# A change to a kernel

A Trainium2 kernel in raw Bass. Each change is traced through the code before it is run; then its result is given, and at the end why.

## The inputs

From the reference program:

~~~python
D_MODEL = 1024
BATCH = 1
SEQ = 2048
DEPTH = 1
DEC_BATCH = 8
DEC_SEQ = 8
PAST_LEN = 16384
PAGE_SIZE = 128
PLE_DIM = 256
MIX_WIDTH = D_MODEL
POOL_WIDTH = MIX_WIDTH // 2
POOL_WINDOWS = (2, 4, 8, 16)
POOL_GROUPS = len(POOL_WINDOWS)
POOL_GROUP_DIM = POOL_WIDTH // POOL_GROUPS
POOL_BUF = max(POOL_WINDOWS) - 1
GLA_VDIM = MIX_WIDTH - POOL_WIDTH
GLA_HEADS = 4
GLA_HEAD_V = GLA_VDIM // GLA_HEADS
GLA_KDIM = GLA_VDIM // 2
GLA_HEAD_K = GLA_KDIM // GLA_HEADS
GLA_GATE_RANK = 16
GLA_GATE_NORMALIZER = 16.0
GLA_CHUNK = 64
D_FF = 2816
CONV_W = 3
CONV_BUF = CONV_W - 1
EPS = 1e-6
SPLIT_IDX = (
    POOL_WIDTH,
    POOL_WIDTH + GLA_KDIM,
    POOL_WIDTH + 2 * GLA_KDIM,
    POOL_WIDTH + 2 * GLA_KDIM + GLA_VDIM,
    POOL_WIDTH + 2 * GLA_KDIM + GLA_VDIM + GLA_GATE_RANK,
)
IN_PROJ_DIM = SPLIT_IDX[-1] + GLA_VDIM
kernel_name = "pool_gla_hybrid_decode_step"
_drawn_inputs = setup_inputs
def setup_inputs(seed: int = 0) -> dict:
    key = jax.random.key(seed)
    ks = list(jax.random.split(key, 32))
    ctr = [0]
    def nrm(shape, scale):
        kk = ks[ctr[0]]
        ctr[0] += 1
        return jax.random.normal(kk, shape, jnp.float32) * scale
    def gain(shape):
        return 1.0 + nrm(shape, 0.02)
    Ld = (DEPTH,)
    return {
        "x_prompt": nrm((BATCH, SEQ, D_MODEL), 1.0),
        "x_sample": nrm((DEC_BATCH, DEC_SEQ, D_MODEL), 1.0),
        "state_pool": nrm(Ld + (DEC_BATCH, POOL_BUF, POOL_WIDTH), 1.0),
        "state_gla": nrm(Ld + (DEC_BATCH, GLA_HEADS, GLA_HEAD_K, GLA_HEAD_V), 1.0),
        "state_conv": nrm(Ld + (DEC_BATCH, CONV_BUF, D_FF), 1.0),
        "p_prompt": nrm(Ld + (BATCH, SEQ, PLE_DIM), 1.0),
        "p_sample": nrm(Ld + (DEC_BATCH, DEC_SEQ, PLE_DIM), 1.0),
        "g_pre_mix": gain(Ld + (D_MODEL,)),
        "w_in": nrm(Ld + (D_MODEL, IN_PROJ_DIM), D_MODEL ** -0.5),
        "w_gk2": nrm(Ld + (GLA_GATE_RANK, GLA_KDIM), GLA_GATE_RANK ** -0.5),
        "b_gk2": nrm(Ld + (GLA_KDIM,), 0.02),
        "w_pool": nrm(Ld + (POOL_GROUPS, POOL_GROUP_DIM, POOL_GROUP_DIM), POOL_GROUP_DIM ** -0.5),
        "pool_scale": gain(Ld + (POOL_WIDTH,)),
        "gla_norm": gain(Ld + (GLA_HEAD_V,)),
        "w_o": nrm(Ld + (MIX_WIDTH, D_MODEL), MIX_WIDTH ** -0.5),
        "g_post_mix": gain(Ld + (D_MODEL,)),
        "g_pre_ffn": gain(Ld + (D_MODEL,)),
        "w_up": nrm(Ld + (D_MODEL, 2 * D_FF), D_MODEL ** -0.5),
        "w_conv": nrm(Ld + (CONV_W, D_FF), CONV_W ** -0.5),
        "b_conv": nrm(Ld + (D_FF,), 0.02),
        "w_down": nrm(Ld + (D_FF, D_MODEL), D_FF ** -0.5),
        "g_post_ffn": gain(Ld + (D_MODEL,)),
        "w_ple": nrm(Ld + (PLE_DIM, D_MODEL), PLE_DIM ** -0.5),
        "w_ple_gate": nrm(Ld + (D_MODEL, D_MODEL), D_MODEL ** -0.5),
    }
def setup_inputs(seed=0):
    import zlib
    import numpy as np
    out = dict(_drawn_inputs(seed))
    spreads = {}
    factors = {'b_gk2': 6.265,
     'pool_scale': 4.401,
     'gla_norm': 6.177,
     'g_post_mix': 3.602,
     'g_pre_ffn': 2.809,
     'b_conv': 5.246,
     'g_post_ffn': 4.94}
    for name, (base, spread) in spreads.items():
        noise = np.random.default_rng([zlib.crc32(name.encode()), seed]).standard_normal(out[name].shape)
        drawn = base * np.exp(spread * noise) if base else spread * noise
        out[name] = __import__('jax').numpy.asarray(drawn.astype(out[name].dtype))
    for name, factor in factors.items():
        out[name] = (out[name] * factor).astype(out[name].dtype)
    return out
~~~

## The kernel

This version passes the check below. Parts that the changes do not touch are left out, as marked.

~~~python
from contextlib import ExitStack
import itertools
import concourse.bass as bass
from concourse import mybir
F32 = mybir.dt.float32
F32R = mybir.dt.float32r
U8 = mybir.dt.uint8
ALU = mybir.AluOpType
ACT = mybir.ActivationFunctionType
P = 128
D = 1024
KD = D // P
SEQ, NSEQ, SLEN = 2048, 8, 8
NS = NSEQ * SLEN
POOLW, POOLG, HIST = 512, 4, 15
WINDOWS = (2, 4, 8, 16)
HEADS, KDIM, VDIM = 4, 64, 128
RANK = 16
FF = 2816
NF = FF // P
PLE = 256
EPS = 1e-6
LN_EXP = "natural_log_exp_and_others"
GATE_NORM = 16.0
LEVELS = (64, 32, 16, 8, 4, 2, 1)
TILES = ((0, 256, NS), (256, 384, 0), (640, 384, 0), (1024, 384, 0), (1408, 384, 0), (1792, 256, 0))
NT = len(TILES)
LAST = NT - 1
TM = 384
CM = TM // P
ZM = 16 + 256 + 24 * NSEQ
GM = 2 + TM
W_IN_UNITS = ([768, 896] + [512, 640] + [None] * 4 + [P * j for j in range(4)] + [1552 + P * j for j in range(4)])
V_COL = 1024
GLOW_COL = 1536
# ... lines 36 to 42 stand in the diff
BUILT = 1 + 9 + 3 + 3 + 4 * len(LEVELS) + 3 + (1 + 1) + 5 + (1 + HEADS) + (1 + 2 * HEADS) + (1 + 3) + (1 + 7) + (1 + 15)
C_GAINS, C_TAPS, C_BCONV, C_SCALE, C_BGK, C_GHEAD = 0, 32, 104, 128, 136, 144
C_GK, C_GLOW, C_POOL, C_ALL = 152, 408, 664, 1176
def chunks(t):
    return TILES[t][1] // P
def pieces(t):
    return chunks(t) + (TILES[t][2] > 0)
def plan():
    units, outs, ticks = [], [], []
    def ple(t, s):
        units.append((t, "ple", s))
        for m in range(4 * s, 4 * s + 4):
            outs.append((t, "ple", m))
            ticks.append((t, "ple", m))
    def full(t, kind, m):
        for table in (units, outs, ticks):
            table.append((t, kind, m))
    for t in range(NT):
        for s in range(16):
            if 4 <= s < 8:
                units.append((t, "in", s))
                if s < 7:
                    ticks.append((t, "in", s))
                else:
                    for c in range(pieces(t)):
                        outs.append((t, "v", c))
                        ticks.append((t, "v", c))
            else:
# ... lines 71 to 83 stand in the diff
        for m in range(3 * KD):
            units.append((t, "down", m))
            ticks.append((t, "down", m))
            if m % 3 == 0:
                outs.append((t, "down", m // 3))
    for s in range(2):
        ple(LAST, s)
    for m in range(KD):
        full(LAST, "gate", m)
    return units, outs, ticks
def made_again(unit):
    t, kind, m = unit
    return t == LAST and (kind == "in" and m % 2 == 1 or kind == "gate" and m >= 3)
UNITS, OUTS, TICKS = plan()
KEPT_NO = {unit[1:]: j for j, unit in enumerate(unit for unit in UNITS if unit[0] == 0 and unit[1] in ("in", "gate", "o"))}
KEEP_LO = [unit[0] == 0 and unit[1:] in KEPT_NO for unit in UNITS]
FOLDED = [unit[0] == 0 and unit[1] == "o" for unit in UNITS]
LOADS_BOTH = [unit[0] > 0 and unit[1] == "o" for unit in UNITS]
NATIVE = [unit[0] == LAST and unit[1] == "gate" and unit[2] < 2 for unit in UNITS]
LOADS_LO = [unit[0] > 0 and unit[1:] in KEPT_NO and not made_again(unit) and not native
            for unit, native in zip(UNITS, NATIVE)]
HIS_MADE = list(itertools.accumulate(not native and not both for native, both in zip(NATIVE, LOADS_BOTH)))
LOS_MADE = list(itertools.accumulate(not loaded and not native for loaded, native in zip(LOADS_LO, NATIVE)))
UNIT_NO = {name: n for n, name in enumerate(UNITS)}
OUT_NO = {name: n for n, name in enumerate(OUTS)}
TICK_NO = {name: n for n, name in enumerate(TICKS)}
class Signal:
    def __init__(self, sem, counts, step=1):
        self.sem, self.step, self.seen = sem, step, 0
        self.first = [sum(counts[:t]) for t in range(len(counts) + 1)]
    def did(self, instruction, t, j=0):
        assert self.seen == self.first[t] + j, (self.seen, self.first, t, j)
        self.seen += 1
        instruction.then_inc(self.sem, self.step)
    def did_two(self, instruction, t, j):
        assert self.seen == self.first[t] + j, (self.seen, self.first, t, j)
        self.seen += 2
        instruction.then_inc(self.sem, 2 * self.step)
    def at(self, t, j=0):
        assert t >= 0
        return self.sem, (self.first[t] + j + 1) * self.step
class Chain:
    def __init__(self, sem):
        self.sem, self.n = sem, 0
    def did(self, instruction):
        self.n += 1
        instruction.then_inc(self.sem, 1)
    def now(self):
        return self.sem, self.n
def hybrid_layer(nc, x_feat, p_feat, z_feat, g_feat, state_gla, packed,
# ... lines 134 to 136 left out
    with ctx:
# ... lines 138 to 144 left out
        def at(name, shape, offset, dtype=F32):
            return nc.alloc_sbuf_tensor_at(name, shape, dtype, offset=offset)
# ... lines 147 to 174 left out
        edge = own("edge", [P, POOLG, 16])
        z_past = own("z_past", [P, POOLG, 16])
        g_past = own("g_past", [P, 2, NF])
        g_state = own("g_state", [P, NSEQ, 2, NF])
        g_tail = own("g_tail", [P, NSEQ, 2, NF])
        S = own("S", [P, 4, 2, P])
        gains = const[:, C_GAINS:C_GAINS + 32].rearrange("p (m k) -> p m k", k=KD)
        taps = const[:, C_TAPS:C_TAPS + 3 * NF].rearrange("p (m k) -> p m k", k=NF)
        bias_conv = const[:, C_BCONV:C_BCONV + NF]
        scale_pool = const[:, C_SCALE:C_SCALE + POOLG]
        bias_gk = const[:, C_BGK:C_BGK + 2]
        gain_head = const[:, C_GHEAD:C_GHEAD + 1]
        w_gk = const[:, C_GK:C_GK + 2 * P]
        w_glow = const[:, C_GLOW:C_GLOW + KD * 32].rearrange("p (k c) -> p k c", c=32)
        w_pool = const[:, C_POOL:C_POOL + POOLG * P].rearrange("p (g c) -> p g c", c=P)
        slot_at = [region(KD * P) for _ in range(SLOTS)]
        stage = [at(f"stage{s}", [P, KD, P], slot_at[s]) for s in range(SLOTS)]
        w_lo = [at(f"w_lo{s}", [P, KD, P], slot_at[s], F32R) for s in range(SLOTS)]
        hi_at = [region(KD * P) for _ in range(SLOTS)]
        w_hi = [at(f"w_hi{s}", [P, KD, P], hi_at[s], F32R) for s in range(SLOTS)]
        w_whole = [at(f"w_whole{s}", [P, KD, P], hi_at[s]) for s in range(SLOTS)]
        xr_at = [region(KD * TM) for _ in range(2)]
        xr = [at(f"xr{n}", [P, KD, TM], xr_at[n]) for n in range(2)]
        S_s = at("S_s", [P, NSEQ, 2, P], xr_at[1])
        h_both_at = region(2 * KD * TM)
        h_at = h_both_at + 4 * KD * TM
        h_both = at("h_both", [P, 2, KD, TM], h_both_at, F32R)
        h_hi, h_lo = h_both[:, 0, :, :], h_both[:, 1, :, :]
        h_full = at("h_full", [P, KD, TM], h_at)
        y_at = region(2 * NF * TM)
        y_both = at("y_both", [P, 2, NF, TM], y_at, F32R)
        y_hi, y_lo = y_both[:, 0, :, :], y_both[:, 1, :, :]
        mixer = Space(y_at, 2 * NF * TM)
        xg_at = mixer.next
        xg_hi = mixer.put("xg_hi", [P, KD, TM], F32R)
        xg_lo = mixer.put("xg_lo", [P, KD, TM], F32R)
        kT = mixer.put("kT", [P, 2, TM])
        qT = mixer.put("qT", [P, 2, TM])
        out_at = mixer.next
        outT = mixer.put("outT", [P, HEADS, TM])
        ogT = mixer.put("ogT", [P, HEADS, TM])
        opnd_at = mixer.next
        opnd = [mixer.put(f"opnd{n}", [P, 2, TM]) for n in range(2)]
        queries = [mixer.put(f"queries{n}", [P, 2, CM * 64]) for n in range(2)]
        A_at = mixer.next
        A = mixer.put("A", [P, 2, 2 * CM, P])
        out_sq = at("out_sq", [P, HEADS, TM], A_at)
        v_at = mixer.next
        v_tok = mixer.put("v_tok", [P, CM, HEADS * P])
        kd_at = mixer.next
        kd_tok = mixer.put("kd_tok", [P, CM, 2, P])
# ... lines 226 to 232 stand in the diff
        first = Space(xg_at, 2 * KD * TM)
        kd_m = first.put("kd_m", [NS, NSEQ, 2 * P])
        z_in = first.put("z_in", [P, NSEQ * HIST * POOLG])
        z_state = first.put("z_state", [P, NSEQ * HIST * POOLG])
        A_s = first.put("A_s", [NS, 2, 2, NS])
        down_at = region(KD * TM)
        ffn_out = at("ffn_out", [P, KD, TM], down_at)
        mixed = at("mixed", [P, KD, TM], down_at)
        conv = Space(down_at, KD * TM)
        gx = [conv.put(f"gx{n}", [P, GM]) for n in range(2)]
        cg = [conv.put(f"cg{n}", [P, TM]) for n in range(2)]
        yf = [conv.put(f"yf{n}", [P, TM]) for n in range(2)]
        y_out_at = region(KD * TM)
        y_out = at("y_out", [P, KD, TM], y_out_at)
        gate_first = Space(y_out_at, KD * TM)
        glow_s = gate_first.put("glow_s", [P, TM])
        gk_log = gate_first.put("gk_log", [P, 2, TM])
        gk_min = gate_first.put("gk_min", [P, 2, TM])
        in_y = Space(y_out_at, KD * TM)
        Z = in_y.put("Z", [P, POOLG, ZM])
        in_y.next = y_out_at + 4 * (KD - 2) * TM
        p_in = in_y.put("p_in", [P, 2, TM])
        norm_at = region(4 * TM)
        norm = Space(norm_at, 4 * TM)
        sq_x = norm.put("sq_x", [P, 2, TM])
        total_x = norm.put("total_x", [P, TM])
        rms_x = norm.put("rms_x", [P, TM])
        gap = [at(f"gap{n}", [P, 2, TM], norm_at + 4 * 2 * TM * n) for n in range(2)]
        rms_heads = at("rms_heads", [P, TM], norm_at)
        rms_rows = at("rms_rows", [P, TM], norm_at, F32R)
        rms_high = at("rms_high", [P, TM], norm_at + 4 * TM, F32R)
        sq_at = region(2 * TM)
        sq = at("sq", [P, 2, TM], sq_at)
        win_spare = at("win_spare", [P, ZM], sq_at)
        x_high, x_low = (at(f"x_half{n}", [P, TM], norm_at + 4 * TM * n, F32R) for n in range(2))
        ones_r = own("ones_r", [P, P], F32R)
        qk = own("qk", [P, 2, TM])
        opnd += [own(f"opnd{n}", [P, 2, TM]) for n in (2, 3)]
        queries += [own(f"queries{n}", [P, 2, CM * 64]) for n in (2, 3)]
        total = own("total", [P, TM])
        rms = own("rms", [P, TM])
        cum = own("cum", [P, 2, TM])
        p_at = region(4 * TM)
        p_hi = at("p_hi", [P, 2, TM], p_at, F32R)
        p_lo = at("p_lo", [P, 2, TM], p_at + 4 * 2 * TM, F32R)
        rms_up = at("rms_up", [P, TM], p_at)
        G = [ctx.enter_context(nc.psum_tensor(f"G{n}", [P, 512], F32)) for n in range(GBANKS)]
        X = [ctx.enter_context(nc.psum_tensor(f"X{n}", [P, 512], F32)) for n in range(8 - GBANKS)]
        def sem(name):
# ... lines 282 to 318 left out
        pool_hi_made, pool_lo_made = signal("pool_hi_made", POOLG), signal("pool_lo_made", POOLG)
        head_hi_made, head_lo_made = signal("head_hi_made", HEADS), signal("head_lo_made", HEADS)
        windows_made, z_saved = signal("windows_made", POOLG), signal("z_saved")
        u_made = signal("u_made", POOLG)
        o_squared, o_added, o_summed, o_rooted = signal("o_squared", KD), signal("o_added", KD - 1), signal("o_summed"), signal("o_rooted")
        mixed_made, x_mixed = signal("mixed_made", KD), signal("x_mixed", KD)
        f_hi_made, f_lo_made = signal("f_hi_made", KD), signal("f_lo_made", KD)
        f_squared, f_added, f_summed, f_rooted = signal("f_squared", KD), signal("f_added", [0] + [KD - 1] * LAST), signal("f_summed", [0] + [1] * LAST), signal("f_rooted")
        first_f_taken = sem("first_f_taken")
        past_put, past_saved = signal("past_put", NF), signal("past_saved", NF)
        tap2_made, tap1_made, tap0_made = signal("tap2_made", NF), signal("tap1_made", NF), signal("tap0_made", NF)
        gelu_made, gelu_scaled = signal("gelu_made", NF), signal("gelu_scaled", NF)
        y_hi_made, y_lo_made = signal("y_hi_made", NF), signal("y_lo_made", NF)
        up_copied, up_gated = signal("up_copied", [0] * LAST + [NF]), signal("up_gated", [0] * LAST + [NF])
        d_copied = signal("d_copied", [0] * LAST + [KD])
        d_squared, d_added, d_summed, d_rooted = signal("d_squared", KD), signal("d_added", KD - 1), signal("d_summed"), signal("d_rooted")
        ffn_made = signal("ffn_made", KD)
        x_done = signal("x_done", KD)
        xg_hi_made, xg_lo_made = signal("xg_hi_made", KD), signal("xg_lo_made", KD)
        p_hi_made, p_lo_made = signal("p_hi_made"), signal("p_lo_made")
        gated, y_added = signal("gated", KD), signal("y_added", KD)
        def width(t):
            return TILES[t][1] + TILES[t][2]
        def prompt(t):
            return TILES[t][1]
        def small(t):
            return TILES[t][2]
        def cols(c):
            return slice(P * c, P * c + P)
        def head_rows(b):
            return slice(64 * b, 64 * b + 64)
        def exact(ap):
            return ap.bitcast(F32)
        def level_view(ap, h, t, side):
            w = width(t) if h <= 4 else prompt(t)
            v = ap[:, :, 0:w].rearrange("p d (n w) -> p d n w", w=2 * h)
            return v[:, :, :, h * side:h * side + h]
        def of_samples(ap, t):
            return ap[:, 16 + prompt(t):16 + prompt(t) + 24 * NSEQ].rearrange("p (s t) -> p s t", t=24)
        def of_tile(ap, t, parts):
            begin = P * parts * sum(width(u) for u in range(t))
            return ap[begin:begin + P * parts * width(t)].rearrange("(p k c) -> p k c", p=P, k=parts)
        def state_no(t, c):
            return (sum(per_chunk[:t]) + c) % 4
        def out_bank(name):
            n = OUT_NO[name]
            return n % GBANKS, n // GBANKS
        def evacuated(name):
            bank, before = out_bank(name)
            return emptied[bank], before + 1
        def level_whole(ap, h, t):
            w = width(t) if h <= 4 else prompt(t)
            return ap[:, :, 0:w].rearrange("p d (n w) -> p d n w", w=2 * h)
        def fold_bank(n):
            return 2 if UNITS[n][2] < 3 else 4
# ... lines 374 to 380 stand in the diff
            return kept[n % SLOTS], 16 * sum(KEEP_LO[k] + FOLDED[k] for k in range(n % SLOTS, n + 1, SLOTS))
        def tick(name):
            return ticks, TICK_NO[name] + 1
        def end_tick(unit):
            t, kind, m = unit
            if (kind, m) == ("in", 7):
                return tick((t, "v", pieces(t) - 1))
            return tick((t, "ple", 4 * m + 3)) if kind == "ple" else tick(unit)
        def parts_of(unit):
            return DOWN_PARTS[unit[2] % 3][1] if unit[1] == "down" else KD
        block = ctx.enter_context(nc.Block())
        @block.sync
        def _(sp):
            keep_next = [0]
            def source(unit):
                t, kind, m = unit
                if kind == "down":
                    first_k, parts = DOWN_PARTS[m % 3]
                    return w_down_units[m // 3, :, first_k:first_k + parts, :]
                return {"in": w_in_units, "o": w_o_units, "up": w_up_units, "ple": w_ple_units,
                        "gate": w_gate_units}[kind][m]
            def keep_los(n):
                for k in range(keep_next[0], n + 1):
                    if FOLDED[k]:
                        sp.wait_ge(hi_made, HIS_MADE[k])
                        sp.dma_start(kept_hi[UNITS[k][2]], exact(w_hi[k % SLOTS][:, :, :])).then_inc(kept[k % SLOTS], 16)
                    if KEEP_LO[k]:
                        sp.wait_ge(lo_made, LOS_MADE[k])
                        sp.dma_start(kept_lo[KEPT_NO[UNITS[k][1:]]], exact(w_lo[k % SLOTS][:, :, :])).then_inc(
                            kept[k % SLOTS], 16)
                keep_next[0] = n + 1
            def load_unit(n):
                unit = UNITS[n]
                if n >= SLOTS:
                    keep_los(n - SLOTS + 1)
                    sp.wait_ge(*end_tick(UNITS[n - SLOTS]))
                    if KEEP_LO[n - SLOTS]:
                        sp.wait_ge(*keeping(n - SLOTS))
                if LOADS_BOTH[n]:
                    s = n % SLOTS
                    sp.dma_start(exact(w_hi[s][:, :, :]), kept_hi[unit[2]]).then_inc(landed[s], 16)
                    sp.dma_start(exact(w_lo[s][:, :, :]), kept_lo[KEPT_NO[unit[1:]]]).then_inc(landed[s], 16)
                    return
                if LOADS_LO[n]:
                    s = n % SLOTS
                    sp.dma_start(w_whole[s][:, :, :], source(unit)).then_inc(landed[s], 16)
                    sp.dma_start(exact(w_lo[s][:, :, :]), kept_lo[KEPT_NO[unit[1:]]]).then_inc(landed[s], 16)
                    return
                dst = stage[n % SLOTS][:, 0:parts_of(unit), :]
                if unit[1] == "ple":
# ... lines 431 to 502 left out
        def _(pool):
# ... lines 504 to 554 left out
            for t in range(NT):
# ... lines 556 to 563 left out
                if small(t):
# ... lines 565 to 567 left out
                    zi = z_in[:, :].rearrange("p (s t g) -> p g s t", s=NSEQ, g=POOLG)
                    for g in range(POOLG):
# ... lines 570 to 588 left out
                if small(t):
                    tail = Z[:, :, 16 + np_:].rearrange("p g (s t) -> p s t g", t=24)
                    for s in range(NSEQ):
                        last = pool.tensor_copy(z_state[:, 60 * s:60 * s + 60].rearrange("p (t g) -> p t g", g=POOLG),
# ... lines 593 to 615 left out
        def _(act):
# ... lines 617 to 622 left out
            def one_hi(n):
                if n < len(UNITS) and FOLDED[n]:
                    s = n % SLOTS
                    act.wait_ge(*landing(n))
                    act.activation(w_hi[s][:, POOLG:KD, :], stage[s][:, POOLG:KD, :], ACT.Copy)
                    act.wait_ge(folds_made, UNITS[n][2] + 1)
                    act.activation(w_hi[s][:, 0:POOLG, :].rearrange("p k c -> p (k c)"), X[fold_bank(n)][:, :],
# ... lines 630 to 749 left out
            def pool_split(t, g):
                act.wait_ge(*u_made.at(t, g))
                act.wait_ge(*tick((t, "in", 15)))
                last = act.activation(h_hi[:, g, 0:prompt(t)], win[g][:, 16:16 + prompt(t)], ACT.Copy)
                if small(t):
                    last = act.activation(h_hi[:, g, prompt(t):width(t)].rearrange("p (s t) -> p s t", t=SLEN),
                                          of_samples(win[g], t)[:, :, 16:24], ACT.Copy)
                pool_hi_made.did(last, t, g)
# ... lines 758 to 785 left out
                act.wait_ge(*evacuated((t, "up", 2 * f)))
                act.wait_ge(*past_put.at(t, f))
                if f >= 2:
                    act.wait_ge(*y_ready(t, f - 2))
                last = act.activation(c[:, 0:np_], x[:, 2:2 + np_], ACT.Identity, scale=tap, bias=bias)
                if small(t):
                    xs = x[:, 2 + np_:2 + np_ + 10 * NSEQ].rearrange("p (s t) -> p s t", t=10)
                    last = act.activation(c[:, np_:w].rearrange("p (s t) -> p s t", t=SLEN), xs[:, :, 2:10],
                                          ACT.Identity, scale=tap, bias=bias)
                tap2_made.did(last, t, f)
                if f == 0:
                    act.preload_act_table(ACT.Gelu_apprx_tanh)
                act.wait_ge(*tap0_made.at(t, f))
                gelu_made.did(act.activation(c[:, 0:w], c[:, 0:w], ACT.Gelu_apprx_tanh), t, f)
            def y_split(t, f):
                act.wait_ge(*y_ready(t, f))
                if t == 0 and f == 0:
                    act.wait_ge(others_stored, 16)
                    act.wait_ge(small_summed, NSEQ)
                y_hi_made.did(act.activation(y_hi[:, f, 0:width(t)], yf[f % 2][:, 0:width(t)], ACT.Copy), t, f)
            def evacuate_down(t, m):
                b, _n = out_bank((t, "down", m))
                act.wait_ge(*tick((t, "down", 3 * m + 2)))
                if m == 0:
                    act.wait_ge(*past_saved.at(t, NF - 1))
                    act.wait_ge(*y_lo_made.at(t, NF - 1))
                if t == LAST:
                    d_copied.did(act.activation(ffn_out[:, m, 0:width(t)], G[b][:, 0:width(t)], ACT.Copy), t, m)
                    return
                square(G[b], sq, total, t, m, d_squared, d_added)
                act.activation(ffn_out[:, m, 0:width(t)], G[b][:, 0:width(t)], ACT.Copy).then_inc(emptied[b], 1)
            def square_joined(m):
                act.wait_ge(*evacuated((LAST, "down", m)))
                square(ffn_out[:, m, :], sq, total, LAST, m, d_squared, d_added)
            def copy_up(f):
                b, _n = out_bank((LAST, "up", 2 * f + 1))
                act.wait_ge(*tick((LAST, "up", 2 * f + 1)))
                if f >= 2:
                    act.wait_ge(*y_lo_made.at(LAST, f - 2))
                up_copied.did(act.activation(yf[f % 2][:, 0:width(LAST)], G[b][:, 0:width(LAST)], ACT.Copy), LAST, f)
            def root_d(t):
                act.wait_ge(*d_summed.at(t))
                d_rooted.did(root(rms, X[4], t), t)
            def x_split(t, m):
                act.wait_ge(*x_done.at(t, m))
                xg_hi_made.did(act.activation(xg_hi[:, m, 0:width(t)], xr[t % 2][:, m, 0:width(t)], ACT.Copy), t, m)
            def p_split(t):
                act.wait_ge(*p_loaded.at(t))
                act.wait_ge(*y_ready(t, NF - 1))
                p_hi_made.did(act.activation(p_hi[:, :, 0:width(t)], p_in[:, :, 0:width(t)], ACT.Copy), t)
# ... lines 836 to 842 stand in the diff
                b, _n = out_bank((t, "gate", m))
                act.wait_ge(*tick((t, "gate", m)))
                if m >= 2:
                    act.wait_ge(*y_added.at(t, m - 2))
                act.activation(sig[:, m % 2, 0:width(t)], G[b][:, 0:width(t)], ACT.Sigmoid).then_inc(emptied[b], 1)
            def finish(n):
                t, kind, m = UNITS[n]
                if kind == "in":
                    evacuate_in(t, m)
                elif kind == "o":
                    evacuate_o(t, m)
                elif kind == "gate":
                    evacuate_gate(t, m)
                elif kind == "up" and t == LAST and m % 2:
                    copy_up(m // 2)
                elif kind == "down" and m % 3 == 2:
                    evacuate_down(t, m // 3)
            act.preload_act_table_set(LN_EXP)
            for m in range(KD):
                square_x(0, m)
            act.wait_ge(built, 4)
            root_x(0)
            make_hi(0)
            for m in range(KD):
                h_split(0, m)
                if m == 1:
                    make_hi(1)
            make_hi(2)
            copy_glow(0)
# ... lines 872 to 878 stand in the diff
                rounds_last = kind == "ple" or (kind, m) == ("gate", 0) and t < LAST or (kind, m, t) == ("o", 0, 0)
                if not rounds_last:
                    make_hi(n + 2)
                if kind == "in":
                    if t == 0 and m == 1:
                        decay_gate(0)
                    if m == 1 and t:
                        root_d(t - 1)
                        p_split(t - 1)
                    if 3 <= m <= 9:
                        decay(t, m - 3)
                    if 3 <= m <= 10 and t:
                        x_split(t - 1, m - 3)
                    if m == 10:
                        decay_chunks(t)
                    if m == 12:
                        copy_kd(t)
                    if m in (14, 15):
                        copy_out(t, m - 14)
                    if m == 15 and small(t):
                        square_out(t)
                if (kind, m) == ("ple", 0) and t < LAST or (kind, m, t) == ("o", 0, 0):
                    u = t + 1 if kind == "ple" else 0
                    if chunks(u) == 3:
                        copy_out(u, 2)
                    if kind == "ple":
                        evacuate_ple(t, 0)
                    if small(u):
                        copy_small_out(u)
                        square_small_out(u)
                    else:
                        square_out(u)
                    if kind == "ple":
                        evacuate_ple(t, 1)
                    act.preload_act_table_set(LN_EXP)
                    if kind == "ple":
                        evacuate_ple(t, 2)
# ... lines 916 to 927 stand in the diff
                    pool_split(0, 0)
                    pool_split(0, 1)
                    root_heads(0)
                    pool_split(0, 2)
                    pool_split(0, 3)
                    for h in range(HEADS):
                        head_split(0, h)
                if kind == "o" and t and m == 0:
                    act.preload_act_table_set(LN_EXP)
                if (kind, m) == ("ple", 1) and t < LAST:
                    evacuate_ple(t, 4)
                    evacuate_ple(t, 5)
# ... lines 940 to 947 stand in the diff
                    f = m // 2
                    if m == 0:
                        if t == 0:
                            root_o(t)
                            make_hi(n + 3)
                            for k in range(KD):
                                f_split(t, k)
                                first_square(xr[0][:, k, :], sq, total, k, f_squared, first_f_taken)
                        else:
                            act.preload_act_table_set(LN_EXP)
                        root_f(t)
                    if m % 2:
                        conv_gelu(t, f)
                    elif m:
                        y_split(t, f - 1)
                if t == LAST and kind == "down" and m % 3 == 1 and m > 1:
                    square_joined(m // 3 - 1)
                if (t, kind, m) == (LAST, "ple", 0):
                    square_joined(KD - 1)
                if kind == "down":
                    if m == 0:
                        y_split(t, NF - 1)
                        act.preload_act_table_set(LN_EXP)
                    if t < LAST:
                        if 1 <= m <= KD:
                            square_x(t + 1, m - 1)
                        if m == 9:
                            high_of_x(t + 1)
                        if m == 10:
                            root_x(t + 1)
                        if m in (12, 13):
                            for k in range(4 * m - 48, 4 * m - 44):
                                h_split(t + 1, k)
                        if m == 13:
                            copy_glow(t + 1)
                        if m == 14:
                            decay_gate(t + 1)
                    elif m == 2:
                        p_split(t)
                if t == LAST and kind == "ple":
                    for q in range(4 * m, 4 * m + 4):
                        if q % 4 == 2:
                            make_hi(n + 2)
                        evacuate_ple(t, q)
                    if m == 0:
                        root_d(t)
                    else:
                        for k in range(KD):
                            x_split(t, k)
# ... lines 997 to 1000 left out
        def _(dve):
# ... lines 1002 to 1010 left out
            def one_lo(n):
                if n < len(UNITS) and FOLDED[n]:
                    s = n % SLOTS
                    dve.wait_ge(hi_made, HIS_MADE[n])
                    dve.tensor_tensor(w_lo[s][:, POOLG:KD, :], stage[s][:, POOLG:KD, :], exact(w_hi[s][:, POOLG:KD, :]),
                                      ALU.subtract)
                    dve.tensor_tensor(w_lo[s][:, 0:POOLG, :].rearrange("p k c -> p (k c)"), X[fold_bank(n)][:, :],
                                      exact(w_hi[s][:, 0:POOLG, :]).rearrange("p k c -> p (k c)"),
# ... lines 1019 to 1197 left out
            def scale_pool_rows():
                dve.wait_ge(tables_loaded, 16)
                dve.tensor_tensor(w_pool, w_pool, scale_pool.unsqueeze(2).broadcast_to([P, POOLG, P]),
# ... lines 1201 to 1341 left out
            def gate(t, m):
                w = width(t)
                x = sig[:, m % 2, 0:w]
                dve.wait_ge(*evacuated((t, "gate", m)))
                gated.did(dve.tensor_tensor(x, x, ple_block(t, m)[:, 0:w], ALU.mult), t, m)
                dve.wait_ge(*gated.at(t, m))
                if m == 0:
                    dve.wait_ge(*z_saved.at(min(t + 1, LAST)))
                y_added.did(dve.tensor_tensor(y_out[:, m, 0:w], x, xr[t % 2][:, m, 0:w], ALU.add), t, m)
# ... lines 1351 to 1354 left out
            for m in range(1, KD + 1):
                if m < KD:
                    norm_x(0, m)
                if m in (1, 3):
                    make_lo(m // 2)
                h_rest(0, m - 1)
            for n, (t, kind, m) in enumerate(UNITS):
                make_lo(n + 1)
                if kind == "in":
                    if t == 0 and m == 1:
                        make_lo(n + 2)
                        dve.wait_ge(built, BUILT)
                        least_gate(0)
                        sum_gate(0)
                        scale_pool_rows()
                    if m == 0 and t:
                        add_d(t - 1, KD - 1)
                    if m == 2 and t:
                        p_rest(t - 1)
                    if m == 4:
                        make_qk(t)
                    if 4 <= m <= 10:
                        make_operand(t, m - 4)
                    if m == 6:
                        take_diag(t)
                    for level in {6: (0,), 7: (1,), 8: (2,), 9: (3,), 10: (4, 5), 11: (6,)}.get(m, ()):
                        take_scores(t, level)
                    if 3 <= m <= 9:
                        make_gap(t, m - 3)
                    if 1 <= m <= 8 and t:
                        norm_ffn(t - 1, m - 1)
                        add_ffn(t - 1, m - 1)
                    if m == 10:
                        chunk_gap(t)
                    if m == 11:
                        decayed_kq(t)
                    if m == 13:
                        if small(t):
                            mask_kd()
                        for c in range(chunks(t)):
                            next_state(t, c)
                    if m in (14, 15):
                        make_u(t, 2 * m - 28)
                        make_u(t, 2 * m - 27)
                    if m in (12, 14, 15) and t:
                        for k in {12: (0, 1, 2, 3), 14: (4, 5), 15: (6, 7)}[m]:
                            x_rest(t - 1, k)
                if (kind, m) == ("gate", 0) and t < LAST or (kind, m, t) == ("o", 0, 0):
                    u = t + 1 if kind == "gate" else 0
# ... lines 1404 to 1410 stand in the diff
                    scale_head(u, 0)
                    for h in range(1, HEADS):
# ... lines 1413 to 1424 stand in the diff
                        next_small_state(m - 1)
                if (kind, m) == ("ple", 1) and t < LAST:
                    add_o(t + 1, KD - 1)
# ... lines 1428 to 1437 stand in the diff
                    if m == 0:
                        if t:
                            gate(t - 1, KD - 1)
                        else:
                            add_o(t, KD - 1)
                            make_lo(n + 2)
                            for k in range(KD + 1):
                                if k < KD:
                                    norm_mixed(t, k)
                                    add_mixed(t, k)
                                if k:
                                    f_rest(t, k - 1)
                            make_lo(n + 3)
                    if t == 0 and m in (6, 10, 14, 18):
                        next_small_state(3 + (m - 2) // 4)
                    if m % 2:
                        gate_scale(t, f)
                        if f:
                            y_rest(t, f - 1)
                        add_taps(t, f)
                    elif m:
                        gate_up(t, f - 1)
                if kind == "down":
                    if m == 0:
                        gate_up(t, NF - 1)
                    if m == 1:
                        y_rest(t, NF - 1)
                    if t == LAST:
                        if m % 3 == 0 and m:
                            join_down(t, m // 3 - 1)
                        if m % 3 == 1 and m >= 6:
                            add_d(t, m // 3 - 1)
                    elif m % 3 == 0 and m >= 6:
                        add_d(t, m // 3 - 1)
                    if t < LAST:
                        if 2 <= m <= KD:
                            add_x(t + 1, m - 1)
                        if m == 9:
                            low_of_x(t + 1)
                        if m in (11, 12):
                            for k in range(4 * m - 44, 4 * m - 40):
                                norm_x(t + 1, k)
                        if m == 14:
                            least_gate(t + 1)
                            h_rest(t + 1, 0)
                            h_rest(t + 1, 1)
                        if m == 15:
                            sum_gate(t + 1)
                        if m in (16, 17, 18):
# ... lines 1487 to 1490 left out
                if t == LAST and kind == "ple":
# ... lines 1492 to 1505 left out
                if t == LAST and kind == "gate" and m:
                    gate(t, m - 1)
            gate(LAST, KD - 1)
        @block.tensor
        def _(pe):
# ... lines 1511 to 1673 left out
            def fold(n):
# ... lines 1675 to 1678 left out
                for g in range(POOLG):
# ... lines 1680 to 1753 left out
            def mix_lo_made(t, k):
                return pool_lo_made.at(t, k) if k < POOLG else head_lo_made.at(t, k - POOLG)
# ... lines 1756 to 1810 left out
            def ple_out(n, q):
# ... lines 1812 to 1816 left out
                ps = open_bank((t, "ple", 4 * half + q))
# ... lines 1818 to 1847 left out
            for n, (t, kind, m) in enumerate(UNITS):
# ... lines 1849 to 1874 left out
                elif kind == "ple":
# ... lines 1876 to 1883 left out
                elif kind == "gate":
# ... lines 1885 to 1921 left out
_OUTS = [(D * (SEQ + NS),), (P, POOLG, 16), (1, 1, HEADS, KDIM, VDIM), (P, 2, NF),
         (P, NSEQ * HIST * POOLG), (1, NSEQ, HEADS, KDIM, VDIM), (P, NSEQ, 2, NF)]
def kernel(**inputs):
# ... lines 1925 to 1972 left out
    for g in range(POOLG):
# ... lines 1974 to 1993 left out
~~~

## The check

Each version is built for the chip and then run in the instruction-level simulator with its race detector on. The run must end, and the outputs must be finite and agree with the reference within bounds. A version can fail by a data race, a semaphore race, a deadlock, NaN or inf, wrong values, a read of memory that it has not written, or a refusal by the build. The simulator fills memory that was never written with NaN and refuses most reads of bytes that still belong to an earlier tile. The race detector takes semaphore waits and drains, with what follows from them, as order. Queue order serves between TensorE's matmuls and transposes, except in the row-tile case below; on another engine it does not order a compute instruction's write after an earlier compute instruction's read, whatever the distance. It also counts as data races, when nothing orders them, two engines on one PSUM bank and 32-partition quadrant, reads included; two matmuls from different row tiles of one tiling mode into one bank and quadrant; and two Pool instructions in which different Q7 cores both read or both write the same 16 partitions, the cores being counted from each operand's start partition. A wait on an engine's compute instruction covers its earlier compute instructions. Most reads of SBUF or PSUM bytes last written under another tensor's name are refused, padding included.

## Change 1, to the kernel above

~~~diff
--- before.py
+++ after.py
@@ -36,7 +36,7 @@
 DOWN_PARTS = ((0, 8), (8, 7), (15, 7))
 SLOTS = 4
 GBANKS = 3
-EARLY_GATES = 3
+EARLY_GATES = (2, 3, 3, 3, 3)
 SMALL = (0, 4, 1, 5, 2, 6, 3, 7)
 HEAD_BANKS, HEADS_SUM_BANK = ((4, 3, 0, 1), (4, 1, 2, 0)), 3
 Y_PIECES = (((0, 3), (3, 6), (6, 8)), ((0, 4), (4, 7), (7, 8)))
@@ -71,13 +71,13 @@
                 full(t, "in", s)
         if t:
             ple(t - 1, 0)
-            for m in range(EARLY_GATES):
+            for m in range(EARLY_GATES[t - 1]):
                 full(t - 1, "gate", m)
         for m in range(KD):
             full(t, "o", m)
         if t:
             ple(t - 1, 1)
-            for m in range(EARLY_GATES, KD):
+            for m in range(EARLY_GATES[t - 1], KD):
                 full(t - 1, "gate", m)
         for m in range(2 * NF):
             full(t, "up", m)
@@ -226,7 +226,7 @@
         after = Space(opnd_at, 2 * 2 * TM + 2 * 2 * CM * 64)
         win = [after.put(f"win{g}", [P, ZM]) for g in range(POOLG)]
         ple = at("ple", [P, 4, TM], v_at)
-        ple_end = at("ple_end", [P, TM], A_at)
+        ple_end = at("ple_end", [P, 2, TM], A_at)
         sig = at("sig", [P, 2, TM], kd_at)
         ple_last = at("ple_last", [P, KD, TM], out_at)
         h_first = at("h_first", [P, KD, 256 + NS], A_at)
@@ -374,7 +374,7 @@
         def ple_block(t, m):
             if t == LAST:
                 return ple_last[:, m, :]
-            return ple_end[:, :] if m == KD - 1 else ple[:, m % 4, :]
+            return ple_end[:, m - KD + 2, :] if m >= 4 + EARLY_GATES[t] else ple[:, m % 4, :]
         def landing(n):
             return landed[n % SLOTS], 16 * sum(1 + LOADS_LO[k] for k in range(n % SLOTS, n + 1, SLOTS))
         def keeping(n):
@@ -836,7 +836,7 @@
             def evacuate_ple(t, m):
                 b, _n = out_bank((t, "ple", m))
                 act.wait_ge(*tick((t, "ple", m)))
-                if t < LAST and 4 <= m < KD - 1:
+                if t < LAST and 4 <= m < 4 + EARLY_GATES[t]:
                     act.wait_ge(*gated.at(t, m - 4))
                 act.activation(ple_block(t, m)[:, 0:width(t)], G[b][:, 0:width(t)], ACT.Copy).then_inc(emptied[b], 1)
             def evacuate_gate(t, m):
@@ -872,7 +872,7 @@
             for n, (t, kind, m) in enumerate(UNITS):
                 if kind == "in" and m == 13:
                     act.preload_act_table(ACT.Silu)
-                if kind == "gate" and m in ((1, EARLY_GATES + 1) if t < LAST else (1,)):
+                if kind == "gate" and m in ((1, EARLY_GATES[t] + 1) if t < LAST else (1,)):
                     act.preload_act_table(ACT.Sigmoid)
                 if n:
                     finish(n - 1)
@@ -916,12 +916,12 @@
                         evacuate_ple(t, 3)
                 if (kind, m) == ("gate", 0) and t < LAST:
                     root_heads(t + 1)
-                    pool_split(t + 1, 0)
-                    pool_split(t + 1, 1)
+                    for g in range(2 if EARLY_GATES[t] > 2 else POOLG):
+                        pool_split(t + 1, g)
                 if (kind, m) == ("gate", 1) and t < LAST:
                     for h in range(HEADS):
                         head_split(t + 1, h)
-                if (kind, m) == ("gate", 2) and t < LAST:
+                if (kind, m) == ("gate", 2) and t < LAST and EARLY_GATES[t] > 2:
                     pool_split(t + 1, 2)
                     pool_split(t + 1, 3)
                 if (kind, m, t) == ("o", 0, 0):
@@ -940,8 +940,8 @@
                     root_o(t + 1)
                     evacuate_ple(t, 6)
                     evacuate_ple(t, 7)
-                if kind == "gate" and t < LAST and m >= EARLY_GATES:
-                    for k in ((0, 1), (2, 3), (4, 5), (6, 7), ())[m - EARLY_GATES]:
+                if kind == "gate" and t < LAST and m >= EARLY_GATES[t]:
+                    for k in ((0, 1), (2, 3), (4, 5), (6, 7), (), ())[m - EARLY_GATES[t]]:
                         f_split(t + 1, k)
                         f_square(t + 1, k)
                 if kind == "up":
@@ -1404,7 +1404,7 @@
                     gate_heads(u)
                     if u > 1:
                         split_rms_rows(u)
-                    for g in range(POOLG if t == 0 and kind == "o" else 2):
+                    for g in range(POOLG if kind == "o" or EARLY_GATES[t] == 2 else 2):
                         pool_rest(u, g)
                 if (kind, m) == ("gate", 1) and t < LAST or (kind, m, t) == ("o", 0, 0):
                     u = t + 1 if kind == "gate" else 0
@@ -1413,12 +1413,12 @@
                         scale_head(u, h)
                         head_rest(u, h - 1)
                     head_rest(u, HEADS - 1)
-                if (kind, m) == ("gate", 2) and t < LAST:
+                if (kind, m) == ("gate", 2) and t < LAST and EARLY_GATES[t] > 2:
                     pool_rest(t + 1, 2)
                     pool_rest(t + 1, 3)
                 if kind == "o":
                     if m == 0 and t:
-                        gate(t - 1, EARLY_GATES - 1)
+                        gate(t - 1, EARLY_GATES[t - 1] - 1)
                     if m >= 2:
                         add_o(t, m - 1)
                     if t == 0 and 1 <= m <= 4:
@@ -1428,10 +1428,10 @@
                     norm_step(t + 1, 0)
                     norm_step(t + 1, 1)
                 if kind == "gate" and t < LAST:
-                    if m >= EARLY_GATES:
-                        for s in ((2, 3), (4, 5), (6,), (7, 8), (9,))[m - EARLY_GATES]:
+                    if m >= EARLY_GATES[t]:
+                        for s in ((2, 3), (4, 5), (6,), (7, 8), (9,), ())[m - EARLY_GATES[t]]:
                             norm_step(t + 1, s)
-                    if m not in (0, EARLY_GATES):
+                    if m not in (0, EARLY_GATES[t]):
                         gate(t, m - 1)
                 if kind == "up":
                     f = m // 2
~~~

### Trace

**Step 1. The hunks in order.**
- H1: `EARLY_GATES` becomes the tuple `(2, 3, 3, 3, 3)`.
- H2: `plan()` uses `EARLY_GATES[t - 1]`, so tile 0's gate 2 moves behind tile 1's "o" units and `ple(0, 1)`. This reorders UNITS, OUTS and TICKS.
- H3: `ple_end` at `A_at` grows from `[P, TM]` to `[P, 2, TM]`.
- H4: `ple_block` sends blocks m >= 4 + EARLY to `ple_end[:, m - 6]`.
- H5: the `gated` wait in `evacuate_ple` covers 4 <= m < 4 + EARLY.
- H6: the Sigmoid preload index is per tile.
- H7: on Activation, tile 1's pool splits 2 and 3 move into (0, gate, 0).
- H8: the late-gate `f_split` table is indexed per tile and has one more entry.
- H9, H10: `pool_rest` is distributed on Vector to match.
- H11: at (o, 0), `gate(t - 1, EARLY_GATES[t - 1] - 1)`.
- H12: the `norm_step` table has one more entry, and the skipped gate is per tile.

**Step 2. Tuple indices.** `plan` reads index t-1 for t = 1..5, that is 0..4, and there are five entries. `ple_block` returns before the index when t == LAST. The preload tuple is inside `if t < LAST else (1,)`. `t < LAST` stands before the index in the gate 2 tests. For H9 the enclosing test admits a gate with t < LAST, or tile 0's o. No index reaches 5.

**Step 3. Unit order and weight slots.** Around tile 1 the order is now in 0..15, (0,ple,0), (0,gate,0), (0,gate,1), (1,o,0..7), (0,ple,1), (0,gate,2..7), (1,up,...). Does a slot count go stale? `landing`, `keeping`, `HIS_MADE`, `LOS_MADE` and `KEPT_NO` are all derived from UNITS, and `end_tick` from TICKS, which `plan` reorders with it. Tile 0's kept order stays in, o, gate 0..7, so the DRAM numbering is unchanged. `sp.wait_ge(*end_tick(UNITS[n - SLOTS]))` guards each reload, and so does `keeping(n - SLOTS)` where `KEEP_LO[n - SLOTS]` holds. At gate 0, unit n+2 is now (1,o,0). It has `LOADS_BOTH`, and `HIS_MADE` leaves it out of the count, as it does for any o with t > 0. The body of `make_hi` is left out, but it already has to treat these units that way. The rounding calls still go by n.

**Step 4. G banks.** `out_bank` gives `n % 3, n // 3` from OUT_NO. Do the evacuations follow OUTS? Activation's `finish(n - 1)` runs gate 0 at gate 1, gate 1 at (o, 0), and then the o's. Blocks ple 4..7 come at (ple, 1), after o 7, and gate 2 at gate 3. That is exactly the OUTS order, so each `emptied` value still names its block. The banks rotate by one in this stretch, and every printed user looks the bank up.

**Step 5. The ple slots for tile 0.** Blocks 0..3 sit in `ple[:, 0..3]`. Blocks 4 and 5 reuse slots 0 and 1, and `4 <= m < 6` waits for `gated.at(0, 0)` and `(0, 1)`. Vector does gate(0,0) at unit gate 1 and gate(0,1) at (o, 0) by H11, both before (ple, 1), so the waits can be met. Block 6 would have overwritten slot 2, which gate(0,2) has not read yet. It goes to `ple_end[:, 0]`, since 6 >= 6, and block 7 goes to index 1. For t = 1..4, blocks 4, 5 and 6 reuse slots 0..2 behind `gated` 0..2, and block 7 goes to index 1, since 7 >= 7. Writer and reader both call `ple_block`, so the tensor names agree too.

**Step 6. What lies under the second half of `ple_end`?** In units of TM words from `y_at`: xg takes 16, kT and qT 4 (20), outT and ogT 8 (28), opnd 4 (32), queries 2 (34). `A_at` is therefore 34 and A covers 34..37; v begins at 38 and kd at 42. `ple_end` covers 34 and 35, inside A and clear of `ple` and `sig`.
 The same bytes were `out_sq` heads 0 and 1. Could Activation's new write overtake TensorE's read of `out_sq[:, 1]`? The write comes at (ple, 1). Activation runs `root_heads(t + 1)` at gate 0, which needs the summed squares of all heads. Its wait line is left out, but root_heads takes its value from that sum, and its instruction is on the same queue before the evacuation. The old write to index 0 relied on the same sum, which reads both head blocks. The older readers of A had to finish before `out_sq` was written over the whole area.
 The next writers are y_lo blocks 12 and 13, since 34 - 22 = 12. `gate` ends its read with `dve.wait_ge(*gated.at(t, m))`, for m = 7 at up 0. `y_rest` 12 and 13 come on that same engine much later. This closes on a wait and not on queue distance.

**Step 7. Gate calls on Vector for tile 0.** Unit gate 0: none. Gate 1: gate(0,0). (o,0): gate(0,1). Gate 2: skipped by `m not in (0, EARLY_GATES[t])`. Gates 3..7: gate(0,2)..gate(0,6). Up 0: gate(0,7). Each block is handled once and in order, so the assertions in `Signal.did` hold. For tile 3, gates 1 and 2 do 0 and 1, (o,0) does 2, gate 3 is skipped, gate 4 does 3. The order is also right there.
 Activation's `evacuate_gate(0,2)` at unit gate 3 waits for y_added(0,0); `evacuate_gate(0,3)` waits for y_added(0,1), which was made at (o,0). There is no circle.

**Step 8. The pool splits that moved.** In tile 0's gate 0, Activation runs pool_split(1, 0..3). Each waits for `u_made.at(t, g)`, made by Vector at in 14 and 15, and for `tick((t, "in", 15))`, so the last projection no longer reads h_hi. Vector's pool_rest runs g = 0..3 in gate 0 because `EARLY_GATES[0] == 2`. head_split and head_rest stay in gate 1. Both engines skip the g = 2, 3 part at gate 2, so nothing is signalled twice. What would happen if only one side had moved? The assertion would fire; both moved. TensorE's o units go by `mix_lo_made(t, k)`, keyed by block, and all those signals precede Vector's (o, 0).

**Step 9. Late tables.** Tile 0 has m - 2 = 0..5: f_split gets (0,1), (2,3), (4,5), (6,7), (), () and norm_step gets (2,3), (4,5), (6,), (7,8), (9,), (). There are six entries each, and the pairing per position is unchanged. Tiles 1..4 use five. All norm steps finish before up 0.

**Step 10. Activation tables.** root_heads(1) at gate 0 runs under LN_EXP, set at (ple, 0). Sigmoid is preloaded at gate 1, before gate 0's evacuation, and at gate 3, before gate 2's. `act.preload_act_table_set(LN_EXP)` at (o, 0) comes after `finish(n - 1)` has evacuated gate 1. No function loses its set.

**Step 11. Stores of y_out.** `Y_PIECES` holds a first piece (0, 3) in one arrangement. y_added(0,2) now arrives only after tile 1's o units. Would a store waiting for it on a queue block the weight loads for those units? That needs a store placed at a fixed position instead of one tied to its gate unit. Those lines are left out, as are the TensorE lines for gate units, and neither can be traced here. This remains the open risk, and a failure from it would be a hang.

**Step 12. Weighing.** The printed lines form a consistent move: slot reuse, waits, order of signals and table lengths all fit at 2 and at 3. The riskiest new access is the write of `ple_end[:, 1]` over `out_sq`. It is closed on the producer's side by root_heads(t + 1) needing the complete sum, and on the consumer's side by `dve.wait_ge(*gated.at(t, m))` before y_lo 13. The forecast is a pass, with a store or load position in the unprinted lines as the remaining doubt.

Verdict before the run: it passes the check (chance of passing: 80 in 100).

### Result

The version passed the check. It also gave the right result on a Trainium2 chip.

## Why change 1 passed

A near version deadlocked:

~~~text
DeadlockException: Deadlock detected!
simulate(): machine quiescent with 17 timeline(s) still parked — deadlock:
  core 0 I-16656: parked on SemWait { wait: SyncWait { sync_type: semaphore, id: 112, ant_name: Some("lo_made"), wait_mode: sem_ge_imm, wait_value: Some(98), wait_reg: None }, receive_overhead_ns: 12 }
  core 0 I-2176: parked on SemWait { wait: SyncWait { sync_type: semaphore, id: 194, ant_name: Some("f_lo_made"), wait_mode: sem_ge_imm, wait_value: Some(16), wait_reg: None }, receive_overhead_ns: 8 }
[cut]
~~~

From that version to this one:

~~~diff
--- before.py
+++ after.py
@@ -227,5 +227,5 @@
         win = [after.put(f"win{g}", [P, ZM]) for g in range(POOLG)]
         ple = at("ple", [P, 4, TM], v_at)
-        ple_end = at("ple_end", [P, TM], A_at)
+        ple_end = at("ple_end", [P, 2, TM], A_at)
         sig = at("sig", [P, 2, TM], kd_at)
         ple_last = at("ple_last", [P, KD, TM], out_at)
@@ -375,5 +375,5 @@
             if t == LAST:
                 return ple_last[:, m, :]
-            return ple_end[:, :] if m == KD - 1 else ple[:, m % 4, :]
+            return ple_end[:, m - KD + 2, :] if m >= 4 + EARLY_GATES[t] else ple[:, m % 4, :]
         def landing(n):
             return landed[n % SLOTS], 16 * sum(1 + LOADS_LO[k] for k in range(n % SLOTS, n + 1, SLOTS))
@@ -837,5 +837,5 @@
                 b, _n = out_bank((t, "ple", m))
                 act.wait_ge(*tick((t, "ple", m)))
-                if t < LAST and 4 <= m < KD - 1:
+                if t < LAST and 4 <= m < 4 + EARLY_GATES[t]:
                     act.wait_ge(*gated.at(t, m - 4))
                 act.activation(ple_block(t, m)[:, 0:width(t)], G[b][:, 0:width(t)], ACT.Copy).then_inc(emptied[b], 1)
~~~

The weak place is ple block 6 of tile 0. With `EARLY_GATES[0] == 2`, `gate(0, 2)` runs only after tile 1's o units and `ple(0, 1)`.

The near version kept `4 <= m < KD - 1`, so at (ple, 1) Activation's `evacuate_ple(0, 6)` waited for `gated.at(0, 2)`. Vector's `gate` first does `dve.wait_ge(*evacuated((t, "gate", m)))`. For gate 2 that comes from `evacuate_gate`, which Activation reaches only in `finish(n - 1)` at unit (0, gate, 3), behind the parked wait. This is a circle.

In the message, a waiter for `f_lo_made` 16 is parked; 16 is block 7 of tile 1, since each tile gives 8. Tile 1's `f_split` calls stand later in Activation's program, so this and the `lo_made` 98 wait are likely downstream. The printed part does not show the `gated` wait.

The passing version sends block 6 to `ple_end[:, 0]` through `m >= 4 + EARLY_GATES[t]` and limits the wait to blocks 4 and 5. Their gates run before (ple, 1). The second `ple_end` row keeps block 7 off block 6. The deciding rule comes from the code: a wait must not need a later instruction of its own queue.

The trace in hindsight. The forecast was right. Step 5 decided it, with step 7's schedule: blocks 4 and 5 wait for gates 0 and 1, and block 6 has its own row. It named the overwrite that a shared slot risks, not the circle that the old wait makes.

Step 8 is false in "The assertion would fire": had only Activation moved, Vector's `pool_rest` 2 and 3 at gate 2 would still signal once and in order, but behind tile 1's o units that need them, so a hang would be expected (not run).

Step 6 on the sum behind `root_heads`, step 3 on `make_hi` and step 8 on TensorE's waits rest on left-out lines. The pass settles step 11's doubt about stores and loads. The layout, table and index counts recount correctly.

To carry over. When a unit is moved later in a shared schedule, take each buffer-reuse wait on its signal and check that the signal's producer does not need an instruction standing behind that wait on the waiting engine. If it does, check that the reused slot and the wait's range were changed together.
